# A change to a kernel

A Trainium2 kernel in raw Bass. Each change is traced through the code before it is run; then its result is given, and at the end why.

## The inputs

From the reference program:

~~~python
D_MODEL = 1024
BATCH = 1
SEQ = 1024
DEPTH = 1
DEC_BATCH = 8
DEC_SEQ = 4
PAST_LEN = 1024
PAGE_SIZE = 128
PLE_DIM = 256
GROUP_W = D_MODEL // 4
CONV_W = 3
POOL_WINDOWS = (2, 4, 8, 16)
POOL_GW = GROUP_W // len(POOL_WINDOWS)
POOL_BUF = max(POOL_WINDOWS) - 1
DSA_HEADS = 4
DSA_HD = GROUP_W // DSA_HEADS
IDX_HEADS = 8
IDX_HD = 64
IDX_SCALE = IDX_HEADS ** -0.5 * IDX_HD ** -0.5
TOPK_MAX = 256
DIFF_HEADS = 4
DIFF_VD = GROUP_W // DIFF_HEADS
DIFF_QD = DIFF_VD // 2
D_FF = 2816
Q_BLOCK = 128
EPS = 1e-6
SPLIT_SIZES = (GROUP_W, GROUP_W, GROUP_W,
               GROUP_W,
               DSA_HEADS * DSA_HD, DSA_HD, DSA_HD,
               IDX_HEADS * IDX_HD, IDX_HEADS, IDX_HD,
               DIFF_HEADS * 2 * DIFF_QD, DIFF_HEADS * 2 * DIFF_QD, DIFF_HEADS * DIFF_VD)
D_IN = sum(SPLIT_SIZES)
kernel_name = 'hymba_style_hybrid_decode_step'
~~~

The reference program's inputs, by name, type and shape:

~~~text
x_prompt: float32 [1, 1024, 1024]
x_sample: float32 [8, 4, 1024]
state_conv_a: float32 [1, 8, 2, 256]
state_pool: float32 [1, 8, 15, 256]
state_ffn: float32 [1, 8, 2, 2816]
cache_c_k: float32 [80, 1, 128, 64]
cache_c_v: float32 [80, 1, 128, 64]
cache_c_idx: float32 [80, 1, 128, 64]
cache_d_k: float32 [80, 1, 128, 4, 64]
cache_d_v: float32 [80, 1, 128, 4, 64]
page_table: int32 [8, 8]
p_prompt: float32 [1, 1, 1024, 256]
p_sample: float32 [1, 8, 4, 256]
norm_mix: float32 [1, 1024]
w_in: float32 [1, 1024, 2760]
conv_a: float32 [1, 3, 256]
pool_maps: float32 [1, 4, 64, 64]
pool_scale: float32 [1, 256]
diff_lambda: float32 [1, 4, 32]
diff_subln: float32 [1, 64]
w_out: float32 [1, 1024, 1024]
norm_ffn: float32 [1, 1024]
w_gate: float32 [1, 1024, 2816]
w_up: float32 [1, 1024, 2816]
conv_ffn: float32 [1, 3, 2816]
w_down: float32 [1, 2816, 1024]
norm_ple: float32 [1, 1024]
w_ple_gate: float32 [1, 1024, 1024]
w_ple: float32 [1, 256, 1024]
norm_final: float32 [1024]
~~~

## The kernel

This version passes the check below. Parts that the changes do not touch are left out, as marked.

~~~python
import math
from contextlib import ExitStack
import numpy as np
import concourse.bass as bass
from concourse import mybir
P = 128
D = 1024
KC = D // P
SEQ, DB, DT = 1024, 8, 4
NS = DB * DT
NT = SEQ + NS
QT = SEQ // P
# ... lines 13 to 28 left out
NA = TA * P
NB = NT - NA
NBP = SEQ - NA
CB = NB // 2
TC = NT // 3
PROJ = ([(name, c) for c in range(2) for name in ("gc", "gh", "gb")] + [("ka", 0)] + [("qi", j) for j in range(4)]
        + [("cv", 0), ("dv", 0), ("dv", 1), ("pv", 0), ("pv", 1), ("dk", 0), ("dk", 1), ("dq", 0), ("dq", 1), ("cq", 0), ("cq", 1)])
NZ = len(PROJ)
# ... lines 37 to 43 left out
TILES = list(range(TA, QT))
# ... lines 45 to 50 left out
W_OUT = NZ
W_FF = W_OUT + KC
W_PLE = W_FF + 3 * FC
W_PG = W_PLE + 2
W_DA = W_PG + KC
# ... lines 56 to 61 stand in the diff
OUTS = {"y": (KC, P, NT), "st_mix": (P, 2, 1 + DB, 17), "st_ffn": (P, FC, 1 + DB, 2), "c_k": (HD, NT), "c_v": (HD, NT),
        "c_idx": (HD, NT), "d_k": (2, P, NT), "d_v": (2, P, NT)}
def layout(pieces):
    at, out = 0, {}
# ... lines 66 to 74 left out
PARAM, PARAM_N = layout([("g_mix", KC), ("g_ffn", KC), ("g_ple", KC), ("g_final", KC), ("conv_a", 6),
                         ("pool_scale", 2), ("conv_ffn", FC * 3), ("subln", 1)])
def ff_block(kind, f, half=0):
    g = f // 2
# ... lines 79 to 85 stand in the diff
    QUANTA += [("pb", b, c, 24, len(ORDER) - 1) for c in range(2)]
# ... lines 87 to 93 stand in the diff
        SKIPPED.append(len(ORDER) - 1)
    QUANTA.append((kind, f, 0, KC if f < FSPLIT else 3 * KC, len(ORDER) - 1))
def add_down(g, part):
    if g < QUADS:
        ORDER.append(W_DA + 4 * g + part)
        SKIPPED.append(len(ORDER) - 1)
        QUANTA.extend(("d", g, 2 * part + m, 4, len(ORDER) - 1) for m in range(2))
    else:
        ORDER.append(ff_block("d", FSPLIT + 2 * (g - QUADS), part))
        QUANTA.extend(("d", g, 4 * part + m, 6, len(ORDER) - 1) for m in range(4))
def down_of(f):
    return f // 4 if f < FSPLIT else QUADS + (f - FSPLIT) // 2
def add_downs(f):
    if f == FSPLIT - 1 or 4 <= f < FSPLIT:
        add_down(f // 4 - 1, f % 4)
    elif f >= FSPLIT + 2:
        add_down(down_of(f) - 1, f % 2)
    elif f >= FSPLIT:
# ... lines 112 to 124 left out
Q_OF = {q[:3]: n for n, q in enumerate(QUANTA)}
NQ = len(QUANTA)
NFIRST = len(ORDER)
LAST_Q = {q[4]: n for n, q in enumerate(QUANTA)}
FIRST_Q = {q[4]: n for n, q in reversed(list(enumerate(QUANTA)))}
# ... lines 130 to 137 left out
diff_pairs_left = list(range(DB // 2))
# ... lines 139 to 144 left out
pairs_left = list(range(DB // 2))
# ... lines 146 to 155 left out
NU_A = 4
# ... lines 157 to 179 left out
MM = [(n, j) for n, q in enumerate(QUANTA) for j in range(q[3]) if q[0] != "pa"]
LENGTH = [CB if QUANTA[n][0] == "pb" else 4 * NA if QUANTA[n][4] in SKIPPED else NA for n, _ in MM]
N_PB, N_OUT = 2 * NZ * 24, KC * 24
# ... lines 183 to 200 left out
for n in range(NZ):
# ... lines 202 to 209 left out
for n in range(NZ, NQ):
    kind, f, c = QUANTA[n][:3]
# ... lines 212 to 217 left out
        at = put(FREE_AT, min(DONE[gate] + 1, limit(gate + 2)), gate)
        at = put(CONV_AT, min(at + 1, last), f)
        at = put(TANH_AT, min(at + 1, last), f)
        tanh_at = at
        at = put(MUL_AT, min(max(at, DONE[n] + 1), last), f)
# ... lines 223 to 226 left out
for s in range(NZ + 2, NFIRST):
    if s in SKIPPED:
        continue
    first = limit(FIRST_Q[s])
    at = put(HI_AT, min(DONE[LAST_Q[s - 3]] + 2, first), s)
    put(LO_AT, min(at + 1, first), s)
X_HI_AT = START[Q_OF["u", FSPLIT - 1, 0]]
FIRST_SPLIT = QUANTA[Q_OF["g", FSPLIT, 0]][4]
# ... lines 235 to 239 left out
A_STAGES = ["sign"] + list(range(15)) + ["ties"] + list(range(15, BITS)) + ["mask"]
B_STAGES = ([("sign", j) for j in range(NTOP)] + list(range(15)) + [("ties", 0), ("ties", 1)] + list(range(15, BITS))
            + ["found"] + [(what, j) for j in (NTOP - 1, 0) for what in ("need", "mask")])
def stage_places(stages, first, last, places):
    slots = [(n, p) for n in range(first, last) for p in places]
    weights = [{"sign": 4, "ties": 8, "mask": 6, "found": 2}.get(s[0] if type(s) is tuple else s, 4) for s in stages]
# ... lines 246 to 286 left out
def chunks(n):
    kind, i, h = ITEMS[n]
    return {"none": 0, "sdiff": 2, "sdsa": 1}.get(kind, 1 if i < 4 else 2 if i < 6 else 3)
# ... lines 290 to 295 left out
for n in range(NN):
# ... lines 297 to 301 left out
    USES += MISC_AT.get(n, [])
# ... lines 303 to 310 left out
    return use[0] in ("so", "y", "wcol", "dsum") or use[0] == "tr" and use[2] == 1
# ... lines 312 to 314 left out
def build(nc, d):
# ... lines 316 to 318 left out
    with ExitStack() as ctx:
        def sb(name, shape, dt=f32):
            return ctx.enter_context(nc.sbuf_tensor(name, shape, dt))
        def sem(name):
            return ctx.enter_context(nc.semaphore(name))
        AT_H = 0
        AT_XA = AT_H + KC * NT
        AT_XB = AT_XA + 2 * KC * NA
        AT_Z = AT_XB + 2 * KC * NB
# ... lines 328 to 333 left out
        def at(name, shape, word, dt=f32):
            n = 1
            for a in shape[1:]:
                n *= a
            assert word + n <= MEM
            return nc.alloc_sbuf_tensor_at(name, shape, dt, offset=base + 4 * word)
        H = at("H", [P, KC, NT], AT_H)
# ... lines 341 to 347 stand in the diff
        wl = at("wl", [P, 3, KC, P], AT_W, f32r)
        wh = at("wh", [P, 3, KC, P], AT_W + 3 * KC * P, f32r)
        TN_a, TN_b = at("TN_a", [P, 3, NA], AT_TN), at("TN_b", [P, 3, NB], AT_TN)
# ... lines 351 to 356 left out
        SC = at("SC", [P, SC_N], AT_XB)
        PT_b = at("PT_b", [P, 2, SEQ], AT_XB + SC_N)
        gu_a, gu_rest_a = at("gu_a", [P, 6, NA], AT_XB + SC_N + 2 * SEQ), at("gu_rest_a", [P, 2, NA], AT_Z + (GH + 1) * NT)
        gs_a, gs_rest_a = at("gs_a", [P, 6, NA], AT_XB + SC_N + 2 * SEQ, f32r), at("gs_rest_a", [P, 2, NA], AT_Z + (GH + 1) * NT, f32r)
        kring = at("kring", [P, 4, NPG, PAGE], AT_XB + SC_N)
        JUNK = AT_XB + SC_N + 2 * SEQ + 6 * NA
# ... lines 363 to 389 left out
        Y_out_a, Y_out_b = at("Y_out_a", [P, KC, NA], AT_XA), at("Y_out_b", [P, KC, NB], AT_XB)
# ... lines 391 to 407 left out
        stats = sb("stats", [P, 20])
        diag_s = sb("diag_s", [NS, NS])
        eps = sb("eps", [P, 1])
        neghalf = sb("neghalf", [P, QT])
        subln = sb("subln", [P, 1])
        ps8 = ctx.enter_context(nc.psum_tensor("ps", [P, 8, 512], f32))
# ... lines 414 to 427 left out
        def flat(u, rows=slice(0, P)):
            return ps8[rows, 2 * (u % 2):2 * (u % 2) + 2].rearrange("p a b -> p (a b)")
        samples = lambda a: a[:, SEQ:NT].rearrange("p (b t) -> p b t", t=DT)
        part_a, part_b = slice(0, NA), slice(NA, NT)
        class Chain:
# ... lines 433 to 446 left out
                self.n += 1
                ins.then_inc(self.sem, 1)
                return self.n
# ... lines 450 to 457 stand in the diff
        w_raw = [sem(f"w_raw{s}") for s in range(3)]
        w_hi, w_lo = sem("w_hi_split"), sem("w_lo_split")
        dense_mm = sem("dense_products")
        w_used = sem("w_used")
        evac = sem("evacuated")
        def split_hi(act, slot, load_no):
            act.wait_ge(w_raw[slot], 16 * load_no)
            nc.scalar.activation(wh[:, slot], wr[:, slot], ACT.Copy).then_inc(w_hi, 1)
        def hi_of(act, s):
            split_hi(act, s % 3, s // 3 + 1)
        def split_lo(dve, s, slot):
            dve.wait_ge(w_hi, split_no(s) + 1)
            nc.vector.tensor_tensor(wl[:, slot], wr[:, slot], wh[:, slot].bitcast(f32), ALU.subtract).then_inc(w_lo, 1)
        def lo_of(dve, s):
            split_lo(dve, s, s % 3)
        def load_block(sp, block, slot):
            src = d["weights"][block] if type(block) is int else d["weights"][bass.ds(block, 1)].rearrange("o p k m -> p (o k) m")
            sp.dma_start(wr[:, slot], src).then_inc(w_raw[slot], 16)
        def three(t, w_at, x_at, k):
            return ((wh, wl, wh)[t])[:, w_at, k], (x_at[0], x_at[0], x_at[1])[t]
        class Norm:
            def __init__(self, signals, turn, src, gain, rows, sums, factors, split=None, out=None):
                self.turn, self.signals = turn, signals
                self.src, self.gain, self.rows, self.sums, self.factors = src, p_(gain), rows, sums, factors
                self.split, self.out = split, out
                self.width = factors.shape[-1]
                self.full, self.rest = self.width // P, self.width % P
                self.sq, self.sum, self.stat, self.std, self.diag, self.bcast, self.xn, self.hi, self.lo, self.rec = signals
            def until(self, eng, signal, value):
                unsplit = KC * (self.signals is first_norms and self.turn > 1 and signal in (self.hi, self.lo))
                each = {self.sq: KC, self.sum: KC - 1, self.xn: KC, self.hi: KC, self.lo: KC}.get(signal, 1)
                eng.wait_ge(signal, self.turn * each + value - unsplit)
            def tiles(self):
                return [(t, P if t < self.full else self.rest) for t in range(self.full + (self.rest > 0))]
            def square(self, act, k):
# ... lines 493 to 506 stand in the diff
                    self.until(dve, self.sum, k - 1)
                nc.vector.tensor_tensor(self.rows[0], self.rows[0], self.rows[1 + k % 2], ALU.add).then_inc(self.sum, 1)
            def pe_sums(self, pe):
                self.until(pe, self.sum, KC - 1)
# ... lines 511 to 513 left out
            def act_stat(self, act):
                self.until(act, self.stat, 1)
                last = nc.scalar.activation(stats[:, 0:self.full], self.sums[:, 0:self.full], ACT.Identity, bias=eps[:, :], scale=1.0 / D)
                if self.rest:
                    last = nc.scalar.activation(stats[0:NS, QT:QT + 1], self.sums[0:NS, self.full:self.full + 1], ACT.Identity,
                                                bias=eps[0:NS, :], scale=1.0 / D)
                last.then_inc(self.std, 1)
            def pool(self, pool):
                self.until(pool, self.std, 1)
                last = nc.gpsimd.tensor_tensor(stats[:, 10:10 + self.full], stats[:, 0:self.full], neghalf[:, 0:self.full], ALU.pow)
                if self.rest:
                    last = nc.gpsimd.tensor_tensor(stats[0:NS, 10 + QT:11 + QT], stats[0:NS, QT:QT + 1], neghalf[0:NS, 0:1], ALU.pow)
                last.then_inc(self.rec, 1)
            def dve_diag(self, dve):
                self.until(dve, self.rec, 1)
                n = self.full
                last = nc.vector.tensor_tensor(self.rows[0][:, 0:n * P].rearrange("p (t c) -> p t c", c=P),
                                               c_("ident").unsqueeze(1).to_broadcast([P, n, P]),
                                               stats[:, 10:10 + n].unsqueeze(2).to_broadcast([P, n, P]), ALU.mult)
                if self.rest:
                    last = nc.vector.tensor_scalar(diag_s[:, :], c_("ident", NS)[:, 0:NS], stats[0:NS, 10 + QT:11 + QT], None, ALU.mult)
                last.then_inc(self.diag, 1)
            def pe_bcast(self, pe):
                self.until(pe, self.diag, 1)
                for t, w in self.tiles():
                    rhs = self.rows[0][:, t * P:(t + 1) * P] if t < self.full else diag_s[:, :]
                    last = nc.tensor.matmul(self.factors[:, t * P:t * P + w], ones[0:w, :], rhs, start=True, stop=True)
                last.then_inc(self.bcast, 1)
            def dve_scale(self, dve, k):
                if k == 0:
                    self.until(dve, self.bcast, 1)
                if k >= 2 and not self.out:
                    self.until(dve, self.lo, k - 1)
                nc.vector.scalar_tensor_tensor(self.out[k] if self.out else self.rows[1 + k % 2], self.src(k), self.gain[:, k:k + 1], self.factors,
                                               ALU.mult, ALU.mult).then_inc(self.xn, 1)
            def act_hi(self, act, k):
                self.until(act, self.xn, k + 1)
                nc.scalar.activation(self.split[0][:, k], self.rows[1 + k % 2], ACT.Copy).then_inc(self.hi, 1)
            def dve_lo(self, dve, k):
                self.until(dve, self.hi, k + 1)
                nc.vector.tensor_tensor(self.split[1][:, k], self.rows[1 + k % 2], self.split[0][:, k].bitcast(f32),
                                        ALU.subtract).then_inc(self.lo, 1)
            def dve_split(self, dve, first, last):
                for k in range(first, last):
                    self.dve_scale(dve, k)
                    if k:
                        self.dve_lo(dve, k - 1)
                if last == KC:
                    self.dve_lo(dve, KC - 1)
        def norm_signals(name):
            return [sem(f"{name}_{what}") for what in ("squares", "sums", "stat", "std", "diag", "bcast", "scaled", "hi", "lo", "rec")]
# ... lines 565 to 567 left out
        norm_a = Norm(first_norms, 0, lambda k: H[:, k, part_a], "g_mix", tn(TN_a), bank(0), bank(1)[:, 0:NA], (xh_a, xl_a))
        norm_b = Norm(second_norms, 0, lambda k: H[:, k, part_b], "g_mix", [Z[:, QI + r, part_b] for r in range(3)], bank(2),
                      two(4, 2)[:, 0:NB], (xh_b, xl_b))
        norm_ffn_a = Norm(first_norms, 1, lambda k: H[:, k, part_a], "g_ffn", tn(TN_a), bank(7), bank(5)[:, 0:NA], (xh_a, xl_a))
        norm_ffn_b = Norm(second_norms, 1, lambda k: H[:, k, part_b], "g_ffn", tn(TN_b), bank(2), two(6, 2)[:, 0:NB], (xh_b, xl_b))
        norm_ple_a = Norm(first_norms, 2, lambda k: H[:, k, part_a], "g_ple", tn(TR_a), bank(3), bank(3)[:, 0:NA], (xh_a, xl_a))
# ... lines 574 to 601 left out
        def maps_of(n):
            return {"none": 0, "dsa": 1}.get(ITEMS[n][0], 2)
# ... lines 604 to 624 left out
        def split_no(s):
            return s - sum(a < s for a in SKIPPED) if type(s) is int else s - len(SKIPPED)
# ... lines 627 to 634 left out
        def freed(n):
            kind, f, c = QUANTA[n][:3]
            return {"pa": (evac, f + 1), "pb": (evac, NZ + 2 * f + c + 1), "out": (h_out_a, f + 1), "g": (ag_cp, f + 1),
                    "u": (a_mul, f + 1), "d": (h_ffn_a, KC * f + c + 1)}[kind]
        def dense_bank(n):
            return bank({2: 3, 3: 2}.get(n, 6 + n % 2))
        def pe_quantum(pe, n, j):
            kind, f, c, count, s = QUANTA[n]
            out = dense_bank(n)
            if j == 0:
                if s in SKIPPED:
# ... lines 646 to 653 stand in the diff
                    pe.wait_ge(a_mul, 4 * f + count)
                elif kind == "d":
                    pe.wait_ge(ag_lo, 2 * (f - QUADS) + 2)
            k, t = j // 3, j % 3
            if (kind, f) == ("out", 0) and t == 0:
                pe.wait_ge(y_lo_a, k + 1)
            if (kind, f) == ("g", 0):
                norm_ffn_a.until(pe, norm_ffn_a.xn, j + 1)
            if (kind, f) == ("g", FSPLIT) and t == 0:
                pe.wait_ge(xs_lo, k + 1)
            if kind == "d" and f >= QUADS:
                cols = slice(0, NA)
                chunk_no = FSPLIT + 2 * (f - QUADS) + k
                w, x = three(t, s % 3, (gate_up_split(chunk_no, True), gate_up_split(chunk_no, False)), 4 * k + c % 4)
            elif kind in ("g", "u") and f >= FSPLIT:
                cols = slice(0, NA)
                w, x = three(t, s % 3, (xl_a[:, k], xh_a[:, k]), k)
            elif kind == "d":
                cols = slice(0, NA)
                rows = 8 // count
                w, x = wr[:, s % 3, rows * j + c % rows], gate_up_a(4 * f + j)
# ... lines 675 to 704 stand in the diff
            for a in issue(place):
                pe_quantum(pe, *MM[a])
        def z_of(name, j):
            return {"gc": (Z, GC), "gh": (Z, GH), "gb": (H, GB), "qi": (Z, QI), "cv": (Z, CV), "dv": (Z, DV), "pv": (H, PV),
                    "dk": (Z, DK), "dq": (H, DQ), "cq": (H, CQ)}[name], j
        def act_evacuate(act, n):
            kind, f, c, count, s = QUANTA[n]
            act.wait_ge(dense_mm, n + 1)
            name, j = PROJ[f]
            cols, w = (part_a, NA) if kind == "pa" else (slice(NA + c * CB, NA + (c + 1) * CB), CB)
            src = bank(6 + n % 2)[:, 0:w]
            if n == RAW:
                act.wait_ge(evac, RAW)
            if name in ("cv", "dv"):
                act.wait_ge(conv_done, 2 if kind == "pa" else 4)
            if name == "ka":
                for half in range(2):
                    r = slice(HD * half, HD * half + HD)
                    nc.scalar.activation(Z[r, KC2, cols], src[0:HD], ACT.Copy)
                    last = nc.scalar.activation(Z[r, KI2, cols], src[HD:P], ACT.Copy)
            else:
                (where, slot), j = z_of(name, j)
# ... lines 727 to 751 stand in the diff
                if kind == "pb":
                    act_evacuate(act, n)
                if kind == "g":
                    act.wait_ge(dense_mm, n + 1)
                    if f >= 2:
                        act.wait_ge(a_mul, f - 1)
                    nc.scalar.activation(ge_a[:, f % 2, 2:2 + NA], bank(6 + n % 2)[:, 0:NA], ACT.Copy).then_inc(ag_cp, 1)
        def act_dense(act, place):
            for f in TANH_AT.get(place, ()):
# ... lines 761 to 764 left out
            for f in GU_HI_AT.get(place, ()):
                act.wait_ge(a_mul, f + 1)
                nc.scalar.activation(gate_up_split(f, True), gate_up_a(f), ACT.Copy).then_inc(ag_hi, 1)
            for s in HI_AT.get(place, ()):
                if s == FIRST_SPLIT:
                    act.wait_ge(pv_mm, real(SDIFF[-1]) + 1)
                hi_of(act, s)
            if place == X_HI_AT:
                act.wait_ge(tr_mm, TR_OF["sot", SDIFF[-1]] + 1)
                norm_ffn_a.until(act, norm_ffn_a.xn, KC)
                for k in range(KC):
                    nc.scalar.activation(xl_a[:, k], x_a[:, k], ACT.Copy).then_inc(xs_hi, 1)
        row_scale = Z[:, KC2, NA:2 * NA]
# ... lines 778 to 808 stand in the diff
                if kind == "out":
                    if f == 0:
                        dve.wait_ge(x_again_a, 16 * KC)
                    dve.wait_ge(dense_mm, n + 1)
# ... lines 813 to 818 left out
            for f in MUL_AT.get(place, ()):
# ... lines 820 to 833 left out
        def dve_dense(dve, link, place):
            for f in CONV_AT.get(place, ()):
                dve_gate_conv(dve, link, f)
            for f in MUL_AT.get(place, ()):
                if not MUL_FIRST[f]:
                    dve_gate_mul(dve, link, f)
            for f in GU_LO_AT.get(place, ()):
                dve.wait_ge(ag_hi, f - FSPLIT + 1)
                nc.vector.tensor_tensor(gate_up_split(f, False), gate_up_a(f), gate_up_split(f, True).bitcast(f32), ALU.subtract).then_inc(ag_lo, 1)
            for s in LO_AT.get(place, ()):
                lo_of(dve, s)
            if place == X_LO_AT:
                dve.wait_ge(dense_mm, Q_OF["u", FSPLIT - 1, 0] + 1)
                for k in range(KC):
                    dve.wait_ge(xs_hi, k + 1)
                    nc.vector.tensor_tensor(xh_a[:, k], x_a[:, k], xl_a[:, k].bitcast(f32), ALU.subtract).then_inc(xs_lo, 1)
# ... lines 850 to 873 left out
        def dve_conv(dve, link, c, second):
            cols, w = (part_b, NBP) if second else (part_a, NA)
            first = cols.start
            dve.wait_ge(evac, NZ + 2 * PROJ.index(("gb", c)) + 2 if second else PROJ.index(("gb", c)) + 1)
            n = 2 + w + (DB * 6 if second else 0)
            off = 0 if second else 3 * NA
            buf = at_scratch(off, 2 * n)
            U, T = buf[:, 0:n], buf[:, n:2 * n]
            k = p_("conv_a")[:, 3 * c:3 * c + 3]
            tok = lambda a: samples(a)
            if second:
                Us, Ts = (a[:, 2 + w:n].rearrange("p (b t) -> p b t", t=6) for a in (U, T))
                dve.wait_ge(s_early, 16)
                nc.vector.tensor_copy(U[:, 0:2], utail[:, c])
                nc.vector.tensor_copy(Us[:, :, 0:2], early_("st_conv").rearrange("p (c b t) -> p c b t", c=2, t=2)[:, c])
                nc.vector.tensor_tensor(Us[:, :, 2:6], tok(Z[:, GC + c]), tok(Z[:, GH + c]), ALU.mult)
            else:
                nc.vector.memset(U[:, 0:2], 0.0)
            link(nc.vector.tensor_tensor(U[:, 2:2 + w], Z[:, GC + c, first:first + w], Z[:, GH + c, first:first + w], ALU.mult))
            if not second:
                nc.vector.tensor_copy(utail[:, c], U[:, w:w + 2])
            link(nc.vector.tensor_scalar(T[:, 0:n - 2], U[:, 0:n - 2], k[:, 0:1], None, ALU.mult))
            link(nc.vector.scalar_tensor_tensor(T[:, 0:n - 2], U[:, 1:n - 1], k[:, 1:2], T[:, 0:n - 2], ALU.mult, ALU.add))
            link(nc.vector.scalar_tensor_tensor(T[:, 0:n - 2], U[:, 2:n], k[:, 2:3], T[:, 0:n - 2], ALU.mult, ALU.add))
            if second:
                nc.vector.tensor_tensor(tok(H[:, GB + c]), tok(H[:, GB + c]), Ts[:, :, 0:DT], ALU.mult)
                nc.vector.tensor_copy(ST[:, c, 0, 0:2], U[:, w:w + 2])
                nc.vector.tensor_copy(ST[:, c, 1:1 + DB, 0:2], Us[:, :, 4:6])
            nc.vector.tensor_tensor(H[:, GB + c, first:first + w], H[:, GB + c, first:first + w], T[:, 0:w], ALU.mult).then_inc(conv_done, 1)
            dve.wait_ge(conv_done, 2 * second + c + 1)
        def at_scratch(off, n):
            return scratch[:, off:off + n]
        def dve_pool(dve, link, c, second):
            cols, w = (part_b, NBP) if second else (part_a, NA)
            first = cols.start
            dve.wait_ge(evac, NZ + 2 * PROJ.index(("pv", c)) + 2 if second else PROJ.index(("pv", c)) + 1)
# ... lines 910 to 926 left out
            def double(dst, src, step):
                link(nc.vector.tensor_tensor(dst[:, 0:n - 2 * step + 1], src[:, 0:n - 2 * step + 1],
                                             src[:, step:n - step + 1], ALU.add))
            def finish(half, sums, win):
                r = slice(HD * half, HD * half + HD)
                inv = c_("inv_w")[r, c:c + 1]
                off = 16 - win
                if not second:
                    table = c_("inv_cnt")[r, 16 * c:16 * c + 16]
                    link(nc.vector.tensor_tensor(small[r, 0:16], sums[r, off:off + 16], table, ALU.mult))
                    link(nc.vector.tensor_tensor(small[r, 0:16], small[r, 0:16], x[r, 0:16], ALU.subtract))
                last = nc.vector.scalar_tensor_tensor(x[r], sums[r, off:off + w], inv, x[r], ALU.mult, ALU.subtract)
# ... lines 939 to 961 left out
        def pe_misc(pe, use):
            pe_use(pe, use)
            kind = use[0]
            if kind == "v":
                t = use[1]
                w, cols = (P, slice(t * P, t * P + P)) if t < QT else (NS, slice(SEQ, NT))
                pe.wait_ge(evac, NZ if t < TA else NZ + 2 * PROJ.index(("dv", 1)) + 2)
                for j, slot in enumerate((DV, DV + 1, CV)):
                    last = nc.tensor.transpose(use_at(use)[0:w, j * P:(j + 1) * P], Z[:, slot, cols], c_("ident"))
            if kind == "maps":
# ... lines 972 to 974 left out
                cols = part_a if half == 0 else slice(NA + (half - 1) * CB, NA + half * CB)
# ... lines 976 to 985 left out
        def act_misc(act, use):
# ... lines 987 to 993 left out
            if kind == "maps":
                c, half = use[1:]
                cols = part_a if half == 0 else slice(NA + (half - 1) * CB, NA + half * CB)
# ... lines 997 to 1002 left out
        def idx_cols(u):
            i, a, w, p = UNITS[u]
            src = relu_a if u < NU_A else relu_b
            dst = SC_a[:, a:a + w] if u < NU_A else SC[:, SC_AT[i] + a:SC_AT[i] + a + w]
            return src[:, u % 2, :, 0:w], dst
        def pe_idx_unit(pe, u):
            i, a, w, p = UNITS[u]
            if u == 0:
                pe.wait_ge(evac, NZ)
            if u == NU_A:
                pe.wait_ge(evac, 3 * NZ)
# ... lines 1014 to 1020 left out
        def act_idx_unit(act, u):
# ... lines 1022 to 1028 left out
            nc.scalar.activation(idx_cols(u)[0], ps8[:, b:b + 2, 0:w], ACT.Relu, scale=IDX_SCALE).then_inc(idx_relu, 1)
# ... lines 1030 to 1055 left out
        def act_idx_samples(act):
            act.wait_ge(evac, NZ + 2 * PROJ.index(("qi", 3)) + 2)
# ... lines 1058 to 1464 left out
        def act_sample_back(act, n):
            i = ITEMS[n][1]
            act.wait_ge(tr_mm, TR_OF["sot", n] + 1)
            nc.scalar.activation(so[:, 2 * i:2 * i + 2].rearrange("p b (c r) -> p c b r", c=2),
                                 use_at(("sot", n))[:, 0:128].rearrange("p (c b r) -> p c b r", c=2, b=2), ACT.Copy).then_inc(use_cp, 1)
# ... lines 1470 to 1478 left out
        def act_transposed(act, n, c):
# ... lines 1480 to 1485 left out
            pt, src = probs_t(n), use_at(("tr", n, c))
# ... lines 1487 to 1512 left out
        def act_mix_a(act):
# ... lines 1514 to 1517 left out
            for k in range(KC):
                nc.scalar.activation(xh_a[:, k], H[:, k, part_a], ACT.Copy).then_inc(y_hi_a, 1)
        def dve_mix_a(dve):
            for k in range(KC):
                dve.wait_ge(y_hi_a, k + 1)
                nc.vector.tensor_tensor(xl_a[:, k], H[:, k, part_a], xh_a[:, k].bitcast(f32), ALU.subtract).then_inc(y_lo_a, 1)
# ... lines 1524 to 1562 left out
        def dve_maxima(dve, link, n):
# ... lines 1564 to 1571 left out
            for m in range(maps_of(n)):
                u = unit(n, m)
                dve.wait_ge(qk_mm, u + 1)
                src, top = flat(u), mx[:, c + m:c + m + 1]
# ... lines 1576 to 1728 left out
        def pool_mixers(pool, place):
# ... lines 1730 to 1736 left out
            for name, src, block_name, j in STORES:
                if place == pos_after(block_name, j) + 1:
                    pool.wait_ge(evac, NZ + 2 * PROJ.index((block_name, j)) + 2)
                    pool.dma_start(d[name][j] if name[0] == "d" else d[name], src).then_inc(outs_stored, 16)
# ... lines 1741 to 1766 left out
        def idx_page(eng, b, g):
            if b < 2 and g == 0:
                eng.wait_ge(pt_in, 16)
                eng.wait_ge(dense_mm, 3 * NZ)
# ... lines 1771 to 1805 left out
        def sp_second_part(sp):
# ... lines 1807 to 1809 left out
            for place in range(NPOS):
                if place == 0:
                    sp.wait_ge(dense_mm, NZ)
# ... lines 1813 to 1843 left out
        def product_b(pe, first_bank, slot, ready=None):
            order = [(k, c) for k in range(KC) for c in range(2)] if ready else [(k, c) for c in range(2) for k in range(KC)]
            for k, c in order:
                if ready and c == 0:
                    ready(k)
                cols = slice(c * CB, (c + 1) * CB)
# ... lines 1850 to 1853 left out
        def act_mix_b(act):
            act.wait_ge(dy, 2)
            act.wait_ge(use_cp, len(USES))
            for k in range(KC):
                if k == 2:
                    hi_of(act, OB)
                nc.scalar.activation(xh_b[:, k], H[:, k, part_b], ACT.Copy).then_inc(y_hi_b, 1)
            hi_of(act, OB + 1)
        def dve_mix_b(dve):
            for k in range(KC):
# ... lines 1864 to 1867 left out
                nc.vector.tensor_tensor(xl_b[:, k], H[:, k, part_b], xh_b[:, k].bitcast(f32), ALU.subtract).then_inc(y_lo_b, 1)
# ... lines 1869 to 1899 left out
        def act_out(act):
            for m in range(KC):
# ... lines 1902 to 1913 left out
                if m == 4:
                    act.wait_ge(pa_in, 32)
                    for k in range(2):
                        nc.scalar.activation(ph_a[:, k], praw_a[:, k], ACT.Copy).then_inc(p_hi, 1)
# ... lines 1918 to 1933 left out
        def act_ple_a(act, m):
            act.wait_ge(ple_mm, m + 1)
            nc.scalar.activation(PP_a[:, m], bank(4 + m % 2)[:, 0:NA], ACT.Copy).then_inc(ple_cp, 1)
        def two_chunks(a):
            return a.rearrange("p (c t) -> p c t", c=2)
        def dve_out(dve):
            for m in range(KC):
# ... lines 1941 to 1951 left out
                if m == 5:
                    for k in range(2):
                        dve.wait_ge(p_hi, k + 1)
                        nc.vector.tensor_tensor(pl_a[:, k], praw_a[:, k], ph_a[:, k].bitcast(f32), ALU.subtract).then_inc(p_lo, 1)
# ... lines 1956 to 1998 left out
        def pe_down(pe, g, s):
# ... lines 2000 to 2002 left out
            for m in range(KC):
# ... lines 2004 to 2006 left out
                for c in range(2):
# ... lines 2008 to 2010 left out
                    for q in range(2):
                        cols = slice(c * CB, (c + 1) * CB)
# ... lines 2013 to 2017 left out
        def act_gate_up(act, g, s):
            for q in range(2):
# ... lines 2020 to 2027 left out
                nc.scalar.activation(e[:, 2 + NBP:].rearrange("p (b t) -> p b t", t=6)[:, :, 2:6],
                                     bank(1)[:, REST:CB].rearrange("p (b t) -> p b t", t=DT), ACT.Copy).then_inc(g_cp, 1)
# ... lines 2030 to 2039 left out
                nc.scalar.activation(ah_b[:, s % 2, q], gu_b[:, q], ACT.Copy).then_inc(b_hi, 1)
# ... lines 2041 to 2077 left out
        def dve_rest(dve, g, q, s):
            dve.wait_ge(b_hi, 2 * g + q + 1)
            nc.vector.tensor_tensor(al_b[:, s % 2, q], gu_b[:, q], ah_b[:, s % 2, q].bitcast(f32), ALU.subtract).then_inc(b_lo, 1)
        def dve_down(dve, g, s):
            for m in range(KC):
# ... lines 2083 to 2086 left out
                for c in range(2):
# ... lines 2088 to 2091 left out
                    cols = H[:, m, NA + c * CB:NA + (c + 1) * CB]
                    nc.vector.tensor_tensor(cols, cols, down_bank(v), ALU.add).then_inc(h_ffn, 1)
# ... lines 2094 to 2174 left out
        def pe_ple_b(pe):
            pe.wait_ge(p_lo, 4)
            norm_ple_b.until(pe, norm_ple_b.std, 1)
            for m in range(KC):
# ... lines 2179 to 2181 left out
                for c in range(2):
# ... lines 2183 to 2185 left out
                    for q in range(2):
                        cols = slice(c * CB, (c + 1) * CB)
# ... lines 2188 to 2225 left out
        def act_tail(act):
            for m in range(KC):
# ... lines 2228 to 2233 left out
                if 3 <= m < 7:
                    norm_ple_b.act_hi(act, m - 3)
                if m == 2:
                    act.wait_ge(pb_in, 32)
                    for k in range(2):
                        nc.scalar.activation(ph_b[:, k], praw_b[:, k], ACT.Copy).then_inc(p_hi, 1)
            for m in range(KC):
                for c in range(2):
                    v = 2 * m + c
                    act.wait_ge(ple_mm, KC + v + 1)
                    nc.scalar.activation(PP_b[:, m, c * CB:(c + 1) * CB], bank(2 + v % 4)[:, 0:CB], ACT.Copy).then_inc(ple_cp, 1)
                act.wait_ge(h_ple_a, m + 1)
                norm_final_a.square(act, m)
                if m < 4:
                    norm_ple_b.act_hi(act, m + 4)
                if m % 4 == 3:
                    hi_of(act, PL + m // 4 + 2)
            for m in range(KC):
                act.wait_ge(w_used, MLP_USED + m + 1)
                if m + 2 < KC:
                    hi_of(act, PG + m + 2)
# ... lines 2255 to 2258 left out
                if m == 1:
                    norm_ple_b.until(act, norm_ple_b.diag, 1)
                    norm_final_a.act_stat(act)
                if m:
                    act.wait_ge(h_ple, m)
                    norm_final_b.square(act, m - 1)
            act.wait_ge(h_ple, KC)
            norm_final_b.square(act, KC - 1)
            norm_final_a.until(act, norm_final_a.diag, 1)
            norm_final_b.act_stat(act)
        def dve_gate_a(dve, link, m):
            lo_of(dve, GA + m + 2)
# ... lines 2271 to 2273 left out
        def dve_tail(dve, link):
            for m in range(KC):
                for k in {0: range(1, 5), 1: range(5, KC)}.get(m, ()):
# ... lines 2277 to 2280 left out
                if m >= 3:
                    norm_ple_b.dve_split(dve, m - 3, m - 2)
                if m == 2:
                    for k in range(2):
                        dve.wait_ge(p_hi, 2 + k + 1)
                        nc.vector.tensor_tensor(pl_b[:, k], praw_b[:, k], ph_b[:, k].bitcast(f32), ALU.subtract).then_inc(p_lo, 1)
            for m in range(KC):
                if m:
                    norm_final_a.add(dve, m)
                if m < 3:
                    norm_ple_b.dve_split(dve, m + 5, m + 6)
                if m % 4 == 3:
                    lo_of(dve, PL + m // 4 + 2)
            for m in range(KC):
                if m + 2 < KC:
                    lo_of(dve, PG + m + 2)
# ... lines 2297 to 2310 left out
        def sp_store(sp):
            for k in range(KC):
                norm_final_b.until(sp, norm_final_b.xn, k + 1)
# ... lines 2314 to 2316 left out
        def _(sp):
            for k in range(KC):
                sp.dma_start(H[:, k, part_a], d["xT"][k, :, part_a]).then_inc(x_loaded[k // 2], 16)
# ... lines 2320 to 2323 left out
            for k in range(KC):
                sp.dma_start(H[:, k, part_b], d["xT"][k, :, part_b]).then_inc(xb_loaded[k // 2], 16)
            for n in range(3, NZ + 3):
# ... lines 2327 to 2333 left out
        def _(pool):
            pool.dma_start(par[:, :], d["params"]).then_inc(s_gain, 16)
# ... lines 2336 to 2339 left out
            norm_a.pool(pool)
# ... lines 2341 to 2344 left out
            norm_b.pool(pool)
# ... lines 2346 to 2357 left out
            pool.wait_ge(outs_stored, 16 * 7)
            pool.wait_ge(mix_stored, 16)
            pool.wait_ge(st_stored, 16)
# ... lines 2361 to 2375 stand in the diff
                act_mixers(act, place)
                act_dense(act, place)
                act_stage(act, *divmod(place, 4))
# ... lines 2379 to 2385 left out
        def _(dve):
            nc.vector.memset(eps[:, :], EPS)
# ... lines 2388 to 2393 left out
            link = chain.link
            dve.wait_ge(s_gain, 16)
            for k in range(KC):
# ... lines 2397 to 2408 stand in the diff
                dve_mixers(dve, chain, place)
                dve_dense(dve, link, place)
            dve_mix_b(dve)
# ... lines 2412 to 2455 left out
        at, n = CONST[name]
# ... lines 2457 to 2488 left out
        at, n = EARLY[name]
# ... lines 2490 to 2508 left out
        at, n = PARAM[name]
# ... lines 2510 to 2570 left out
~~~

## The check

Each version is built for the chip and then run in the instruction-level simulator with its race detector on. The run must end, and the outputs must be finite and agree with the reference within bounds. A version can fail by a data race, a semaphore race, a deadlock, NaN or inf, wrong values, a read of memory that it has not written, or a refusal by the build. The simulator fills memory that was never written with NaN and refuses most reads of bytes that still belong to an earlier tile.

## Change 1, to the kernel above

~~~diff
--- before.py
+++ after.py
@@ -56,6 +56,7 @@
 GROUPS = FC // 2
 FSPLIT = 12
 RAW = 4
+NORM_B_ROWS = {4: (0, 1), 5: (2,), 6: (3, 4), 7: (5, 6), 8: (7,)}
 QUADS = FSPLIT // 4
 DOWNS = QUADS + (FC - FSPLIT) // 2
 NW = W_DA + 4 * QUADS
@@ -79,7 +80,7 @@
     if kind == "d":
         return W_FF + 6 * g + (8 if g < GROUPS - 1 else 4) + half
     return W_FF + (0 if g == 0 else 6 * g - 2) + 2 * (f % 2) + (kind == "u")
-QUANTA = [("pa", n, 0, 24, n) for n in range(NZ)]
+QUANTA = [("pa", n, 0, KC if n < RAW else 3 * KC, n) for n in range(NZ)]
 ORDER = list(range(NZ))
 for b in range(NZ):
     ORDER.append(b)
@@ -87,7 +88,7 @@
 for m in range(KC):
     ORDER.append(W_OUT + m)
     QUANTA.append(("out", m, 0, 24, len(ORDER) - 1))
-SKIPPED = []
+SKIPPED = list(range(RAW))
 def add_product(kind, f):
     ORDER.append(ff_block(kind, f))
     if f < FSPLIT:
@@ -341,7 +342,7 @@
         xh_a, xl_a = at("xh_a", [P, KC, NA], AT_XA, f32r), at("xl_a", [P, KC, NA], AT_XA + KC * NA, f32r)
         x_a = at("x_a", [P, KC, NA], AT_XA)
         xh_b, xl_b = at("xh_b", [P, KC, NB], AT_XB, f32r), at("xl_b", [P, KC, NB], AT_XB + KC * NB, f32r)
-        xh_raw, xl_raw = at("xh_raw", [P, KC, NA], AT_XB, f32r), at("xl_raw", [P, KC, NA], AT_XB + KC * NA, f32r)
+        x_raw = at("x_raw", [P, KC, NA], AT_XB)
         xh, xl = at("xh", [P, KC, NT], AT_XA, f32r), at("xl", [P, KC, NT], AT_XA + KC * NT, f32r)
         Z = at("Z", [P, NZS, NT], AT_Z)
         wr = at("wr", [P, 3, KC, P], AT_W)
@@ -450,8 +451,7 @@
             def until(self, mark):
                 self.eng.wait_ge(self.sem, mark)
         s_const, s_early, pt_in = sem("constants_loaded"), sem("early_constants"), sem("page_table_loaded")
-        s_gain, row_set = sem("gains_loaded"), sem("row_factors_a")
-        raw_hi, raw_lo = sem("raw_rows_hi"), sem("raw_rows_lo")
+        s_gain, raw_set, row_set = sem("gains_loaded"), sem("raw_rows_set"), sem("row_factors_a")
         outs_stored = sem("outputs_stored")
         x_loaded, xb_loaded = ([sem(f"x_loaded{name}{k}") for k in range(KC // 2)] for name in "ab")
         ones_set, masks_set = sem("ones_set"), sem("masks_set")
@@ -493,14 +493,9 @@
                 if k >= 3:
                     self.until(act, self.sum, k - 2)
                 nc.scalar.activation(self.rows[0 if k == 0 else 1 + k % 2], self.src(k), ACT.Square).then_inc(self.sq, 1)
-            def act_raw(self, act, k):
-                if k == 0:
-                    act.wait_ge(s_gain, 16)
-                nc.scalar.activation(xh_raw[:, k], self.src(k), ACT.Copy, scale=self.gain[:, k:k + 1]).then_inc(raw_hi, 1)
             def dve_raw(self, dve, k):
-                dve.wait_ge(raw_hi, k + 1)
-                nc.vector.scalar_tensor_tensor(xl_raw[:, k], self.src(k), self.gain[:, k:k + 1], xh_raw[:, k].bitcast(f32),
-                                               ALU.mult, ALU.subtract).then_inc(raw_lo, 1)
+                dve.wait_ge(x_loaded[k // 2], 32)
+                nc.vector.tensor_scalar(x_raw[:, k], self.src(k), self.gain[:, k:k + 1], None, ALU.mult).then_inc(raw_set, 1)
             def add(self, dve, k):
                 self.until(dve, self.sq, k + 1)
                 if k > 1:
@@ -646,8 +641,8 @@
                     pe.wait_ge(w_raw[s % 3], 16 * (s // 3 + 1))
                 else:
                     pe.wait_ge(w_lo, split_no(s) + 1)
-                if n >= 4:
-                    pe.wait_ge(*freed(n - 2))
+                if n >= RAW:
+                    pe.wait_ge(*freed(n - 2 if n >= RAW + 2 else n - RAW))
                 if (kind, f) == ("g", 0):
                     pe.wait_ge(h_out_a, KC)
                 if kind == "d" and f < QUADS:
@@ -675,30 +670,33 @@
             elif kind in ("g", "u"):
                 cols = slice(0, NA)
                 w, x = wr[:, s % 3, j], x_a[:, j]
+            elif n < RAW:
+                cols = slice(0, NA)
+                w, x = wr[:, s % 3, j], x_raw[:, j]
             elif kind == "pb":
                 cols = slice(0, CB)
                 w, x = three(t, s % 3, (xh_b[:, k, c * CB:(c + 1) * CB], xl_b[:, k, c * CB:(c + 1) * CB]), k)
             else:
                 cols = slice(0, NA)
-                w, x = three(t, s % 3, (xh_raw[:, k], xl_raw[:, k]) if n < RAW else (xh_a[:, k], xl_a[:, k]), k)
+                w, x = three(t, s % 3, (xh_a[:, k], xl_a[:, k]), k)
             last = nc.tensor.matmul(out[:, cols], w, x, start=j == 0, stop=j == count - 1)
             if j == count - 1:
                 last.then_inc(dense_mm, 1)
         def pe_first_projection(pe):
             for n in range(NZ):
-                for j in range(24):
-                    if n == 0 and j % 3 == 0:
-                        pe.wait_ge(raw_lo, j // 3 + 1)
+                for j in range(QUANTA[n][3]):
+                    if n == 0:
+                        pe.wait_ge(raw_set, j + 1)
                     if n == RAW and j % 3 == 0:
                         norm_a.until(pe, norm_a.lo, j // 3 + 1)
-                    if (n, j) == (1, 12):
+                    if (n, j) == (1, 3):
                         norm_a.pe_sums(pe)
-                    if (n, j) == (2, 12):
+                    if (n, j) == (2, 1):
                         norm_a.pe_bcast(pe)
                     pe_quantum(pe, n, j)
-                if n == 7:
+                if n == 9:
                     norm_b.pe_sums(pe)
-                if n == 10:
+                if n == 12:
                     norm_b.pe_bcast(pe)
             norm_b.until(pe, norm_b.lo, KC)
         def pe_dense(pe, place):
@@ -727,25 +725,18 @@
                 last = nc.scalar.activation(where[:, slot + j, cols], src, ACT.Copy)
             last.then_inc(evac, 1)
         def act_first_projection(act):
-            for n in range(NZ + 1):
+            for n in range(RAW, NZ + 1):
                 if n > RAW:
                     act_evacuate(act, n - 1)
-                if 3 <= n + 2 < NZ + 2:
+                if n < NZ:
                     hi_of(act, n + 2)
-                if n == 1:
-                    norm_a.until(act, norm_a.bcast, 1)
-                    nc.scalar.activation(row_scale, norm_a.factors, ACT.Copy).then_inc(row_set, 1)
-                if n in (1, 2):
-                    for k in range(4 * n - 4, 4 * n):
-                        norm_a.act_hi(act, k)
-                if 3 <= n < 7:
-                    for k in (2 * n - 6, 2 * n - 5):
-                        act.wait_ge(xb_loaded[k // 2], 32)
-                        norm_b.square(act, k)
-                if n == 8:
+                for k in NORM_B_ROWS.get(n, ()):
+                    act.wait_ge(xb_loaded[k // 2], 32)
+                    norm_b.square(act, k)
+                if n == 10:
                     norm_b.act_stat(act)
-                if 11 <= n < 19:
-                    norm_b.act_hi(act, n - 11)
+                if 13 <= n < 21:
+                    norm_b.act_hi(act, n - 13)
         def act_free(act, place):
             for n in FREE_AT.get(place, ()):
                 kind, f, c = QUANTA[n][:3]
@@ -778,31 +769,22 @@
         def dve_evacuate(dve, n):
             where, slot = z_of(*PROJ[n])[0]
             dve.wait_ge(dense_mm, n + 1)
-            dve.wait_ge(row_set, 1)
             nc.vector.tensor_tensor(where[:, slot + PROJ[n][1], part_a], dense_bank(n)[:, 0:NA], row_scale, ALU.mult).then_inc(evac, 1)
         def dve_first_projection(dve, link):
-            for n in range(NZ + 1):
-                if 3 <= n + 2 < NZ + 2:
+            for n in range(RAW, NZ + 1):
+                if n < NZ:
                     lo_of(dve, n + 2)
-                if n == 1:
-                    for m in range(RAW - 2):
-                        dve_evacuate(dve, m)
-                if n in (2, 3):
-                    dve_evacuate(dve, RAW - 4 + n)
-                if n in (1, 2):
-                    norm_a.dve_split(dve, 4 * n - 4, 4 * n)
-                if 3 <= n < 7:
-                    for k in (2 * n - 6, 2 * n - 5):
-                        if k:
-                            norm_b.add(dve, k)
-                if n == 9:
+                for k in NORM_B_ROWS.get(n, ()):
+                    if k:
+                        norm_b.add(dve, k)
+                if n == 11:
                     norm_b.dve_diag(dve)
-                if 11 <= n < 19:
-                    norm_b.dve_split(dve, n - 11, n - 10)
-                if n in (3, 6):
-                    dve_conv(dve, link, n // 3 - 1, False)
-                if n in (16, 17):
-                    dve_pool(dve, link, n - 16, False)
+                if 13 <= n < 21:
+                    norm_b.dve_split(dve, n - 13, n - 12)
+                if n in (8, 10):
+                    dve_conv(dve, link, int(n == 10), False)
+                if n in (15, 21):
+                    dve_pool(dve, link, int(n == 21), False)
         def dve_free(dve, link, place):
             for n in FREE_AT.get(place, ()):
                 kind, f, c = QUANTA[n][:3]
@@ -2361,15 +2343,17 @@
         @block.scalar
         def _(act):
             act.wait_ge(ones_set, 1)
+            nc.scalar.activation(stats[:, 19:20], eps[:, :], ACT.Square)
             for k in range(KC):
                 act.wait_ge(x_loaded[k // 2], 32)
                 norm_a.square(act, k)
-                norm_a.act_raw(act, k)
-                if k == 1:
-                    hi_of(act, 0)
-            hi_of(act, 1)
             norm_a.act_stat(act)
-            hi_of(act, 2)
+            norm_a.until(act, norm_a.bcast, 1)
+            nc.scalar.activation(row_scale, norm_a.factors, ACT.Copy).then_inc(row_set, 1)
+            for k in range(KC):
+                norm_a.act_hi(act, k)
+                if k in (2, 6):
+                    hi_of(act, RAW + k // 4)
             act_first_projection(act)
             for place in range(NPOS):
                 act_free(act, place)
@@ -2397,12 +2381,16 @@
                 norm_a.dve_raw(dve, k)
                 if k:
                     norm_a.add(dve, k)
-                if k == 0:
-                    lo_of(dve, 0)
-            lo_of(dve, 1)
             dve.wait_ge(s_const, 16)
             norm_a.dve_diag(dve)
-            lo_of(dve, 2)
+            dve.wait_ge(row_set, 1)
+            norm_a.dve_split(dve, 0, 4)
+            lo_of(dve, RAW)
+            dve_evacuate(dve, 0)
+            norm_a.dve_split(dve, 4, KC)
+            lo_of(dve, RAW + 1)
+            for m in range(1, RAW):
+                dve_evacuate(dve, m)
             dve_first_projection(dve, link)
             for place in range(NPOS):
                 dve_free(dve, link, place)
~~~

### Trace

1. Hunks in order.
- Adds `NORM_B_ROWS`, which places the eight norm_b rows at trips 4 to 8.
- `QUANTA` "pa" counts become 8 for n < 4, else 24.
- `SKIPPED` starts as [0, 1, 2, 3].
- `xh_raw`/`xl_raw` become the fp32 `x_raw` at AT_XB.
- Semaphores `raw_hi`/`raw_lo` go and `raw_set` comes.
- `act_raw` goes; `dve_raw` becomes a `tensor_scalar` from H.
- `pe_quantum`: the bank wait changes, and quanta 0..3 read `wr` and `x_raw`.
- PE first projection: norm insertions move to (1,3), (2,1), after 9 and after 12.
- ACT and DVE first projections start at RAW with new trips for norm_b, conv and pool.
- `dve_evacuate` loses its `row_set` wait.
- ACT prologue: a Square of eps into stats column 19, the row_scale copy, all act_hi, and hi_of(4), hi_of(5).
- DVE prologue: a row_set wait, splits, lo_of(4), lo_of(5), evacuations 0..3.

2. Sizes. PROJ has 6 + 1 + 4 + 11 = 22 entries, so NZ = 22. `x_raw` takes KC*NA words, half of what xh_raw and xl_raw took at the same address. The operands are fp32 on both sides, the same form as `wr[:, s % 3, j], x_a[:, j]` for "g". One output stays in one bank, as before. The `tensor_scalar` has one SBUF tensor input and a [P,1] gain, both from partition 0. All legal.

3. Do the split counts still match? `split_no(4)` = 4 - 4 = 0 and `split_no(5)` = 1. The prologue issues hi_of(RAW + 2//4) = 4 and hi_of(RAW + 6//4) = 5; the DVE issues lo_of(4), lo_of(5). The loops then do n + 2 for n = 4..21, that is 6..23, and HI_AT starts at NZ + 2 = 24. Each block is split once and in order. Later integer s subtracts the same four extra entries, and a dynamic s subtracts `len(SKIPPED)`. The counts agree.

4. Can a wr load overwrite a block that PE now reads directly? The loop `for n in range(3, NZ + 3)` has its wait among left-out lines. In the passing code `split_hi` writes `wh[:, slot]` with only a `w_raw` wait, while quantum s-3 read that wh slot; for that to be ordered, the load must follow quantum s-3, hence dense_mm at n-2. With that gate, block 3 loads into slot 0 after quantum 0, block 6 after quantum 3, and direct readers are covered. A gate on w_lo alone would leave wh unordered before. The body itself is not shown; the inference is strong.

5. x_raw. The DVE waited `s_gain`, and each dve_raw waits `x_loaded[k // 2]` at 32, then increments raw_set. Quantum 0 runs 8 matmuls with `raw_set` at j + 1, so j=0 wants 1 and j=7 wants 8. Quanta 1..3 follow on the in-order PE. The next writer of AT_XB shown is xh_b: act_hi(0) at n = 13, after act_evacuate(12) waited for dense_mm 13. Ordered.

6. PSUM banks. Quanta 0,1,2,3 use 6,7,3,2. Quantum 4 goes to bank 6: freed(0) = (evac, 1). Quantum 5 to bank 7: freed(1) = (evac, 2). Quantum 6 to bank 6: freed(4), evac 5. norm_b sums write bank 2 after quantum 9, whose wait on freed(7) means evac 8, so quantum 3 has been read. norm_a uses 0 and 1. ACT and DVE both read bank 1: ACT copies the factors and increments row_set, and DVE scales only after `dve.wait_ge(row_set, 1)`. No collision. That wait also covers all later dve_evacuate reads of row_scale.

7. Prologue deadlock? ACT squares wait on sum k-2; DVE adds keep pace. PE: quantum 0, quantum 1 to j=3, pe_sums after sum 7. ACT act_stat, Pool, DVE diag, and PE bcast at (2,1), after quantum 1. ACT copies. DVE split(0,4) leaves lo 0..2 done; act_hi(0..2) precede hi_of(4), whose block loads after quantum 1. DVE lo_of(4), evacuate(0), split(4,8): lo(3) needs act_hi(3), fine. hi_of(5) needs quantum 2, which awaits nothing after bcast. lo(7) needs act_hi(7), after hi_of(5). lo_of(5), then evacuations 1..3; quantum 3 needs block 3, loaded after quantum 0. No cycle.

8. H overwritten early? gb 0 is quantum 2, written to H part_a by the DVE after split(4, KC), so all scales have read x. The sq waits cover ACT squares. ACT evacuation 4 waits evac RAW. So evac grows in one order: DVE to 4, then ACT.

9. Loop trips. n=4: square 0,1, add 1. n=6: square 3 wants sum 1, square 4 wants sum 2, given by DVE trips 4 and 5. n=7: square 6 wants sum 4, given by add 4 at DVE trip 6. n=8: square 7 wants sum 5, from add 5 at trip 7. n=10: act_stat wants the sums after quantum 9, which uses w_lo of trip 7. n=11: diag. bcast follows quantum 12, which needs lo_of(12) at trip 10. n=13: split starts; n=20: `n - 12` = 8, so lo(7) runs after act_hi(7) at trip 20. All reachable.

10. Conv. c=0 at n=8 wants evac 3; c=1 at n=10 wants evac 6. ACT evacuation 11 (cv), at ACT trip 12, wants conv_done 2. DVE trip 10 needs evac 6 and hi_of(12), issued at ACT trip 10. No cycle. Its scratch begins at 3*NA; TN_a rows are no longer in use.

11. Pool. c=0 at 15 wants evac 15, from ACT trip 15. c=1 moved from 17 to 21. Formerly it preceded the last norm_b lo, which PE awaits with `norm_b.until(pe, norm_b.lo, KC)`; now it follows both that and lo_of(23). Could a later writer of scratch have relied on this implied order? The placement of scratch and relu_a and the end of dve_pool are left out, so this remains open. dve_pool writes its H PV slots in place; the waits of their later users are unseen.

12. The new Square reads eps and writes stats column 19. Columns used lie within 0..8 and 10..18, so 19 is free. ACT first waits ones_set; eps is the DVE's first memset. Which instruction increments ones_set is left out, but ACT uses no ones itself, so that wait plausibly covers eps.

13. Weighing: no fault in printed lines. Weights of quanta 0..3 are full fp32, so values should hold. The riskiest new access is PE reading wr directly, closed by the inferred dense_mm gate; x_raw is closed by `pe.wait_ge(raw_set, j + 1)`. The remaining doubt is a data race through the late dve_pool at trip 21 or eps. The forecast is a pass.

Verdict before the run: it passes the check (chance of passing: 73 in 100).

### Result

The version passed the check. It also gave the right result on a Trainium2 chip.

## Why change 1 passed

A near version failed with a data race:

~~~text
PsumBankConflict: PSUM bank conflict (core 0): Activation READ(ps) and the earlier DVE READ(ps) both use PSUM bank 1, partitions 0-31, and nothing orders them: the earlier instruction is DVE instruction #23 and engine Activation is only synchronized with DVE instructions through #21.
[cut]
~~~

From that version to this one:

~~~diff
--- before.py
+++ after.py
@@ -770,5 +770,4 @@
             where, slot = z_of(*PROJ[n])[0]
             dve.wait_ge(dense_mm, n + 1)
-            dve.wait_ge(row_set, 1)
             nc.vector.tensor_tensor(where[:, slot + PROJ[n][1], part_a], dense_bank(n)[:, 0:NA], row_scale, ALU.mult).then_inc(evac, 1)
         def dve_first_projection(dve, link):
@@ -2385,4 +2384,5 @@
             dve.wait_ge(s_const, 16)
             norm_a.dve_diag(dve)
+            dve.wait_ge(row_set, 1)
             norm_a.dve_split(dve, 0, 4)
             lo_of(dve, RAW)
~~~

The risk is bank 1. `norm_a.factors` is `bank(1)[:, 0:NA]`. PE's `pe_bcast` releases two readers at once: ACT's `nc.scalar.activation(row_scale, norm_a.factors, ACT.Copy)` and DVE's `dve_scale`, which takes `self.factors` as its second tensor input. In this version `dve.wait_ge(row_set, 1)` stands before `norm_a.dve_split(dve, 0, 4)`, so DVE touches bank 1 only after ACT's copy has completed.

The near version had that wait only inside `dve_evacuate`, whose first call comes after `dve_split(dve, 0, 4)` and `lo_of(dve, RAW)`. Its run reports an Activation READ and an earlier DVE READ of bank 1, with Activation synchronized only through DVE #21 while the reader is #23. The pair is the `row_scale` copy and a `dve_scale` of that split, the only bank 1 reads that the moved wait newly orders; the message gives the engines, the bank and DVE instruction numbers but no code lines, and counting the DVE's compute instructions makes `dve_diag` #21 and the second `dve_scale` #23.

The rule comes from the message and from the PSUM page of the Trainium skill: two engines on one bank and quadrant collide even when both only read. Dropping the wait inside `dve_evacuate` costs nothing, since every call follows the moved wait on the same queue, so `row_scale` is also written before it is read.

The trace in hindsight. The forecast was right. Step 6 decided it: "DVE scales only after `dve.wait_ge(row_set, 1)`" names both bank 1 readers and their order. Steps 2, 3, 7, 9 and 10 recount correctly: 22 projections, splits 4 to 23, row sums and conv waits. Step 13 ranked the direct `wr` read as riskiest, while the near failure lay in step 6's place. Step 4 rested on an unseen load gate, step 11 on the unseen end of `dve_pool` and scratch users, and step 12 on an unseen increment of `ones_set`; the passing run settles these three doubts for the simulator.

To carry over. When a change makes a second engine read a PSUM bank released by one broadcast, or moves the wait between two such readers, check that the wait stands before the first read of that bank, not merely before the first use of the copy.
